# A change to a kernel

A Trainium2 kernel in Tile. Each change is traced through the code before it is run; then its result is given, and at the end why.

## The inputs

From the reference program:

~~~python
D_MODEL = 1024
BATCH = 1
SEQ = 512
DEPTH = 1
DEC_BATCH = 8
DEC_SEQ = 1
PAST_LEN = 256
PAGE_SIZE = 128
SSM_EXPAND = 2
D_INNER = SSM_EXPAND * D_MODEL
SSM_HEAD_DIM = 64
N_SSM_HEADS = D_INNER // SSM_HEAD_DIM
SSM_GROUPS = 4
SSM_STATE = 128
SSM_CONV = 4
CONV_DIM = D_INNER + 2 * SSM_GROUPS * SSM_STATE
SSD_CHUNK = 128
N_ATT_HEADS = 16
ATT_HEAD_DIM = 64
N_KV_HEADS = 4
Q_PER_KV = N_ATT_HEADS // N_KV_HEADS
ATT_WIDTH = N_ATT_HEADS * ATT_HEAD_DIM
ATT_SCALE = ATT_HEAD_DIM ** -0.5
ROPE_DIM = ATT_HEAD_DIM // 4
ROPE_THETA = 500000.0
CMP_LEN = 32
CMP_STRIDE = 16
CMP_HIDDEN = 2 * ATT_HEAD_DIM
SEL_LEN = 64
SEL_TOPK = 16
WINDOW = 512
Q_BLOCK = 128
N_KV_STREAMS = 4
N_KV_PROJ = 6
D_FF = 2816
FFN_CONV = 3
EPS = 1e-6
NEG = -1e30
BIG = 1e30
TINY = 1e-30
IN_SIZES = (D_INNER, CONV_DIM, N_SSM_HEADS, ATT_WIDTH, N_KV_PROJ * N_KV_HEADS * ATT_HEAD_DIM, 3 * N_ATT_HEADS, 2 * D_MODEL)
D_IN_PROJ = sum(IN_SIZES)
kernel_name = "hybrid_ssd_nsa_convffn_adaln_step"
~~~

The reference program's inputs, by name, type and shape:

~~~text
x_prompt: float32 [1, 512, 1024]
x_sample: float32 [8, 1, 1024]
c_prompt: float32 [1, 1024]
c_sample: float32 [8, 1024]
cache_nsa_kv: float32 [20, 128, 4, 4, 64]
page_table: int32 [8, 2]
cache_win_kv: float32 [8, 256, 2, 4, 64]
state_ssm: float32 [8, 32, 64, 128]
state_ssm_conv: float32 [8, 3, 3072]
state_ffn_conv: float32 [8, 2, 5632]
ada_w: float32 [1024, 6144]
ada_b: float32 [6144]
norm1_w: float32 [1024]
norm2_w: float32 [1024]
final_norm_w: float32 [1024]
w_in: float32 [1024, 9808]
ssm_conv_w: float32 [4, 3072]
ssm_conv_b: float32 [3072]
ssm_dt_bias: float32 [32]
ssm_A_log: float32 [32]
ssm_D: float32 [32]
ssm_norm_w: float32 [2048]
cmp_pe_k: float32 [32, 64]
cmp_w1_k: float32 [32, 64, 128]
cmp_w2_k: float32 [128, 64]
cmp_pe_v: float32 [32, 64]
cmp_w1_v: float32 [32, 64, 128]
cmp_w2_v: float32 [128, 64]
w_ssm_out: float32 [2048, 1024]
w_att_out: float32 [1024, 1024]
w_out: float32 [1024, 1024]
ffn_w_up: float32 [1024, 5632]
ffn_conv_w: float32 [3, 5632]
ffn_conv_b: float32 [5632]
ffn_w_down: float32 [2816, 1024]
~~~

## The kernel

This version passes the check below. Parts that the changes do not touch are left out, as marked.

~~~python
import numpy as np
import concourse.bacc as bacc
import concourse.bass as bass
import concourse.tile as tile
from concourse import mybir
from concourse.bass_utils import run_bass_kernel_spmd
F32 = mybir.dt.float32
F32R = mybir.dt.float32r
BF16 = mybir.dt.bfloat16
I32 = mybir.dt.int32
AF = mybir.ActivationFunctionType
ALU = mybir.AluOpType
AX = mybir.AxisListType
PSUM = bass.MemoryType.PSUM
DRAM = bass.MemoryType.DRAM
P = 128
DM = 1024
SEQ = 512
NB = 8
T = SEQ + NB
KD = DM // P
NF = 22
NPAGE = 20
PAST = 256
# ... lines 25 to 31 left out
    tiles = []
# ... lines 33 to 37 left out
    def add(name, cols):
        names.append(name)
        tiles.append(list(cols))
# ... lines 41 to 74 left out
F_CHUNKS = [(0, 8), (8, 8), (16, 6)]
# ... lines 76 to 94 left out
def layout(a):
# ... lines 96 to 112 left out
    dn = _tiled(a["ffn_w_down"])
    for i, (k0, nk) in enumerate(F_CHUNKS):
        r[f"w_dn{i}"] = np.ascontiguousarray(dn[:, :, k0:k0 + nk])
# ... lines 116 to 138 left out
    selh = np.zeros((32, 16, P), f)
    for t in range(16):
        selh[2 * t, t, :64] = 1
        selh[2 * t + 1, t, 64:] = 1
    r["selh"] = selh
# ... lines 144 to 202 left out
class Weights:
    def __init__(self, nc, pool, jobs, order, raws=3, parts=2):
        self.nc, self.pool, self.jobs, self.raws, self.parts = nc, pool, jobs, raws, parts
# ... lines 206 to 212 stand in the diff
            i = self.loaded
            src, nk, _ = self.jobs[self.order[i]]
            t = self.pool.tile([P, 1024], F32, name=f"wr{i}", tag="wr", bufs=self.raws)
            self.nc.sync.dma_start(t[:, :nk * P], src)
            self.raw[i] = t
# ... lines 218 to 229 stand in the diff
            hi = self.pool.tile([P, 1024], F32R, name=f"wh{i}", tag="wh", bufs=self.parts)
            lo = self.pool.tile([P, 1024], F32R, name=f"wl{i}", tag="wl", bufs=self.parts)
            self.nc.scalar.activation(hi[:, :n], raw[:, :n], AF.Copy)
# ... lines 233 to 238 stand in the diff
        self.ready += 1
        self.load()
    def get(self, key):
        i = self.taken
        if self.dry:
            self.order.append(key)
        assert self.order[i] == key, (self.order[i], key)
        if self.ready <= i:
            self.prepare()
        assert self.ready > i
# ... lines 249 to 256 stand in the diff
        self.order, self.plan, self.windows = order, plan, []
        self.dump = dump or (lambda name, ap: None)
        self.done = set()
        self.n = 0
    def t(self, pool, tag, shape, bufs=1, dt=F32):
        self.n += 1
        return pool.tile(list(shape), dt, name=f"{tag}_{self.n}", tag=tag, bufs=bufs)
    def ps_d(self):
        return self.t(self.ps, "d", [P, 1024], 2)
    def ps_s(self, tag="s"):
        return self.t(self.ps, tag, [P, 512], 4)
    def mm(self, out, l, r, start=True, stop=True):
        return self.nc.tensor.matmul(out, lhsT=l, rhs=r, start=start, stop=stop)
    def tt(self, out, a, b, op, eng=None):
        return (eng or self.nc.vector).tensor_tensor(out=out, in0=a, in1=b, op=op)
    def stt(self, out, a, s, b, op0, op1):
        return self.nc.vector.scalar_tensor_tensor(out=out, in0=a, scalar=s, in1=b, op0=op0, op1=op1)
    def ts(self, out, a, s1, s2=None, op0=ALU.mult, op1=None, eng=None):
        if s2 is None:
            return (eng or self.nc.vector).tensor_scalar(out=out, in0=a, scalar1=s1, scalar2=None, op0=op0)
        return (eng or self.nc.vector).tensor_scalar(out=out, in0=a, scalar1=s1, scalar2=s2, op0=op0, op1=op1)
    def act(self, out, a, func=AF.Copy, bias=None, scale=1.0, accum=None):
        kw = {}
        if bias is not None:
            kw["bias"] = bias
        if accum is not None:
            kw["accum_out"] = accum
        return self.nc.scalar.activation(out, a, func, scale=scale, **kw)
    def c(self, name, i=None, n=1):
        o, w = CONST_OFF[name]
        if i is None:
# ... lines 288 to 290 left out
    def bc(ap, axis, n):
        u = ap.unsqueeze(axis)
        s = list(u.shape)
        s[axis] = n
        return u.to_broadcast(s)
    def need(self, flag):
        while flag not in self.done:
            yield None
    def run(self, main, side=None):
# ... lines 300 to 303 left out
        alive = [main is not None, side is not None]
# ... lines 305 to 312 left out
        while any(alive):
            c = step(0) if alive[0] else 0.0
            blocked = c is None
            assert not blocked or alive[1], "the main stream waits for nothing"
            credit += (c or 0.0) * ratio
            while alive[1] and (credit > 0 or blocked or not alive[0]):
                d = step(1)
                if d is None:
                    assert alive[0] and not blocked, "both streams wait"
                    break
                credit -= d
                if blocked:
# ... lines 325 to 331 stand in the diff
            l = wh[:, k * P:k * P + m], wl[:, k * P:k * P + m]
            r = hi(k), lo(k)
            for j, (a, b) in enumerate(((0, 0), (0, 1), (1, 0))):
# ... lines 335 to 347 stand in the diff
        cp = self.cp
        self.cst = self.t(cp, "cst", [P, CONST_W])
        nc.sync.dma_start(self.cst, A["const"])
# ... lines 351 to 356 left out
    def ada(self, nb):
        d = self.ps_s()
        for kh in range(2):
            w = self.W.get(("ada", nb, kh))
            for k in range(4):
                q = k
# ... lines 363 to 369 stand in the diff
        yield 0.0
        d2 = self.ps_s()
        for i in range(2):
            self.mm(d2[:, i * 16:(i + 1) * 16], s[:, i * P:(i + 1) * P], self.c("sel9"))
        self.tt(self.mod[:, 2 * nb:2 * nb + 2, :], d2[:, 0:32].rearrange("p (a b) -> p a b", a=2),
                self.bc(self.c("ada_b", 2 * nb, 2), 2, 16), ALU.add)
        yield 400.0
    def rstd(self, src, width, out):
        self.act(out, src, AF.Ln, bias=self.c("eps"), scale=1.0 / width)
        self.act(out, out, AF.Exp, scale=-0.5)
    def colsum(self, d, src, start, stop):
        for c0, t0, n in ((OFF, 0, 512 - OFF), (512, 512 - OFF, T - 512 + OFF)):
            self.mm(d[:, c0:c0 + n], self.c("ones"), src[:, t0:t0 + n], start=start, stop=stop)
    def modulate(self, x, rstd_t, k, scale, shift, hi, lo):
        self.tt(x[:, k, :], x[:, k, :], rstd_t, ALU.mult)
    def phase_a(self):
        nc, A, cp = self.nc, self.A, self.cp
        with self.tc.tile_pool(name="pa", bufs=1) as pa:
# ... lines 388 to 390 left out
            self.W.load()
# ... lines 392 to 396 left out
            self.ts(self.sc, tn, 0.5)
# ... lines 398 to 410 left out
            def adas():
                for nb in range(8):
                    yield from self.ada(nb)
# ... lines 414 to 416 left out
            self.stt(a1, self.mod[:, 8:16, :], 1.0, self.bc(self.c("n1w"), 2, 16), ALU.add, ALU.mult)
# ... lines 418 to 420 left out
            self.h_hi = self.t(cp, "S16", [P, KD, T], 4, F32R)
            self.h_lo = self.t(cp, "S16", [P, KD, T], 4, F32R)
            for k in range(KD):
                self.ts(x[:, k, 0:SEQ], x[:, k, 0:SEQ], a1[:, k, 0:1], sh[:, k, 0:1], ALU.mult, ALU.add)
                self.act(self.h_hi[:, k, :], x[:, k, :])
                self.tt(self.h_lo[:, k, :], x[:, k, :], self.h_hi[:, k, :], ALU.subtract,
                        self.nc.gpsimd if k % 2 else None)
            self.dump("h", x)
    def setup_b(self):
        nc, A, cp, pb = self.nc, self.A, self.cp, self.pb
        self.convo = self.t(pb, "convo", [P, 24, 27])
        self.cwh = self.t(pb, "cwh", [P, 24, 4])
        self.ts(self.cwh, self.c("cw").rearrange("p (a b) -> p a b", a=24), 0.5)
        self.cbh = self.t(pb, "cbh", [P, 24])
        self.ts(self.cbh, self.c("cb"), 0.5)
# ... lines 436 to 440 left out
        g = nc.gpsimd
        for k in range(3):
            dst = self.cs_s if k == 0 else tmp
# ... lines 444 to 450 stand in the diff
        self.Y1 = self.t(cp, "S16", [P, KD, T], 4)
        self.SQ = self.t(cp, "SQ", [P, T])
        nc.gpsimd.memset(self.SQ, 0.0)
    def misc(self):
        nc, pb, cp = self.nc, self.pb, self.cp
        d = yield from self.in_tile(("misc", 0))
# ... lines 457 to 463 left out
        self.ts(ga, ga, 0.5, 0.5, ALU.mult, ALU.add)
        r = S("r")
        r = r[0:32]
        self.ts(r, x, 0.0, op0=ALU.max)
# ... lines 468 to 470 left out
        self.act(e, e, AF.Exp)
        u = S("u")
        u = u[0:32]
        self.ts(u, e, 1.0, op0=ALU.add)
# ... lines 475 to 479 left out
        self.ts(eq, u, 1.0, op0=ALU.is_equal)
        self.ts(u, u, 1.0, op0=ALU.subtract)
# ... lines 482 to 489 left out
        self.act(a, self.c("alog")[0:32], AF.Exp)
        self.ts(a, a, -1.0)
        dta = e
        self.ts(dta, dt, a)
        cs = x
        one = u
        nc.vector.memset(one, 1.0)
        for c in range(4):
            sl = slice(c * P, (c + 1) * P)
            nc.vector.tensor_tensor_scan(cs[:, sl], one[:, sl], dta[:, sl], 0.0, ALU.mult, ALU.add)
        for g in range(4):
            nc.sync.dma_start(self.dr_cs[g].rearrange("c r l -> r c l"),
                              cs[8 * g:8 * g + 8, 0:SEQ].rearrange("r (c l) -> r c l", c=4))
        yield 0.0
        ps = self.ps_s()
        ps = ps.rearrange("p (a c r) -> p a c r", a=4, c=4)
        for c in range(4):
            sl = slice(c * P, (c + 1) * P)
            nc.tensor.transpose(ps[:, 0, c, :], cs[:, sl], self.ident[0:32, 0:32])
            nc.tensor.transpose(ps[:, 1, c, :], dt[:, sl], self.ident[0:32, 0:32])
        self.ncs = self.t(pb, "ncs", [P, 4, 32])
        self.ts(self.ncs, ps[:, 0], -1.0)
# ... lines 512 to 516 left out
        self.act(sa[:, 1, :], dta[:, SEQ:T], AF.Exp)
        ps2 = self.ps_s()
        for t in range(16):
            self.mm(ps2[:, t * 16:(t + 1) * 16], self.selh[:, t, :], sa.rearrange("p a b -> p (a b)"))
# ... lines 521 to 523 left out
        ps3 = self.ps_s()
# ... lines 525 to 535 left out
        self.dump("cs", cs)
        self.done.add("dt")
        yield 500.0
    def conv_tile(self, name, i, dst):
        nc, pb = self.nc, self.pb
        d = yield from self.in_tile(name)
# ... lines 542 to 552 left out
    def z_tile(self, t, dst):
        pb = self.pb
        d = yield from self.in_tile(("z", t))
# ... lines 556 to 560 left out
    def group_in(self, g):
        pb = self.pb
        X = self.t(pb, "X", [P, 4, T], 2)
        BC = self.t(pb, "BC", [P, 2, T], 2)
        self.X[g], self.BC[g] = X, BC
        yield from self.conv_tile(("B", g), 16 + g, BC[:, 0, :])
        yield from self.conv_tile(("C", g), 20 + g, BC[:, 1, :])
        for t in range(4):
            yield from self.conv_tile(("x", 4 * g + t), 4 * g + t, X[:, t, :])
        self.done.add(("in", g))
    def group_z(self, g):
        Z = self.t(self.pb, "Z", [P, 4, T], 1)
        self.Z[g] = Z
        for t in range(4):
            yield from self.z_tile(4 * g + t, Z[:, t, :])
# ... lines 576 to 643 stand in the diff
                nc.vector.tensor_copy(Hn, pst3)
# ... lines 645 to 657 stand in the diff
        nc.sync.dma_start(self.A["o_ssmp"][g], H.rearrange("p r d -> p (r d)"))
        self.done.add(("ssd", g))
    def gate(self, g, yd, sl):
        nc, pb = self.nc, self.pb
        n = sl.stop - sl.start
        Z, Y = self.Z[g], self.Y[g]
        self.tt(yd, yd, Z[:, :, sl], ALU.mult)
        sq = self.t(pb, "sq", [P, 4, n], 1)
        self.act(sq, yd, AF.Square)
        self.tt(yd, yd, self.bc(self.c("snw", 4 * g, 4), 2, n), ALU.mult, nc.gpsimd)
        self.act(Y[:, 0, :, sl], yd)
        self.tt(Y[:, 1, :, sl], yd, Y[:, 0, :, sl], ALU.subtract)
        self.tt(sq[:, 0:2], sq[:, 0:2], sq[:, 2:4], ALU.add, nc.gpsimd)
        self.tt(sq[:, 0], sq[:, 0], sq[:, 1], ALU.add, nc.gpsimd)
        self.tt(self.SQ[:, sl], self.SQ[:, sl], sq[:, 0], ALU.add, nc.gpsimd)
    def ssm_step(self, g):
        nc, pb = self.nc, self.pb
        yield from self.need(("in", g))
        yield from self.need("dt")
        X, BC = self.X[g], self.BC[g]
        pq = self.ps_s()
        for j in range(2):
            nc.tensor.transpose(pq[0:NB, j * P:(j + 1) * P], BC[:, j, SEQ:T], self.ident)
# ... lines 681 to 689 stand in the diff
        ys = self.t(pb, "ys", [P, 4, NB], 2)
        yield 200.0
        st = {}
        def load(b):
            st[b] = self.t(pb, "st", [P, 4, P], 2)
            nc.sync.dma_start(st[b], self.A["sst"][g, b])
        load(0)
        for b in range(NB):
# ... lines 698 to 709 stand in the diff
        yd = self.t(pb, "yds", [P, 4, NB], 2)
        self.tt(yd, X[:, :, SEQ:T], self.bc(self.c("D", 4 * g, 4), 2, NB), ALU.mult, nc.gpsimd)
        self.tt(yd, yd, ys, ALU.add)
        self.gate(g, yd, slice(SEQ, T))
        self.dump(f"y{g}", self.Y[g])
        self.done.add(("ssm", g))
        yield 0.0
    def y1(self, g):
        yield from self.need(("ssm", g))
        Y = self.Y[g]
        for j in range(4):
            w = self.W.get(("so", g, j))
# ... lines 722 to 728 stand in the diff
                    self.tt(self.Y1[:, n, :], self.Y1[:, n, :], d[:, OFF:OFF + T], ALU.add)
        self.Y[g] = None
# ... lines 731 to 739 left out
    def cmp_tile(self, h):
        nc, pc = self.nc, self.pc
        d = yield from self.in_tile(("cmp", h))
# ... lines 743 to 755 left out
    def setup_c(self):
        nc, A, pc = self.nc, self.A, self.pc
        self.ropet = self.t(self.mid, "rope", [P, 2, T])
        nc.sync.dma_start(self.ropet, A["rope"])
        pg = self.t(self.mid, "page", [P, 16], dt=I32)
        nc.sync.dma_start(pg, A["page"][0].partition_broadcast(P))
        io = self.t(self.mid, "iota", [P, 16], dt=I32)
        nc.gpsimd.iota(io, [[0, 16]], base=0, channel_multiplier=1)
        self.idx = self.t(self.mid, "idx", [P, 16], dt=I32)
        self.stt(self.idx, pg, P, io, ALU.mult, ALU.add)
        mid = self.mid
        self.kc_hi = self.t(mid, "kc_hi", [P, 4, 32], dt=F32R)
        self.kc_lo = self.t(mid, "kc_lo", [P, 4, 32], dt=F32R)
        self.kc_s = self.t(mid, "kc_s", [P, 2, P])
        self.vc = self.t(mid, "vc", [P, 4, 2, P])
        nc.gpsimd.memset(self.vc, 0.0)
        self.vc_s = self.t(mid, "vc_s", [P, 4, 64])
        self.qs = self.t(mid, "qs", [P, 2, 2, P])
        nc.gpsimd.memset(self.qs, 0.0)
        self.kn = self.t(mid, "kn", [P, 2, 2, NB])
        self.vn = self.t(mid, "vn", [NB, 2, 4, 64])
# ... lines 777 to 780 left out
        nc, A, pc = self.nc, self.A, self.pc
# ... lines 782 to 792 left out
    def compress_s(self, j):
        nc, pc = self.nc, self.pc
        pb = self.ps_s(), self.ps_s()
        for half in range(2):
            w = self.W.get(("w1", j, half))
            o = pb[half].rearrange("p (h i n) -> p i h n", h=4, i=16)
            for i in range(8):
                self.mm(o, w[:, i * P:(i + 1) * P], self.KS[:, :, j, :, i:64:8], start=(i == 0), stop=(i == 7))
                yield 860.0
            self.W.drop(("w1", j, half))
        h1 = self.t(pc, "ch1", [P, 32, 16], 2)
        hs = self.t(pc, "chs", [P, 32, 16], 2)
        self.act(h1, pb[1].rearrange("p (x n) -> p x n", n=16))
        p0 = pb[0].rearrange("p (x n) -> p x n", n=16)
        nc.vector.tensor_copy(hs[:, :, 15:16], h1[:, :, 15:16])
        self.tt(hs[:, :, 0:15], p0[:, :, 0:15], h1[:, :, 1:16], ALU.add)
        self.HS[j] = hs
        yield 0.0
    def compress_p(self, j):
        nc, pc = self.nc, self.pc
        for h in range(4):
            yield from self.need(("cmp", h))
        pa = self.ps_s()
        pp = pa[:, 0:132].rearrange("p (h n) -> p h n", h=4)
        for half in range(2):
            w = self.W.get(("w1", j, half))
            for i in range(8):
                pr = half * 8 + i
                self.mm(pp, w[:, i * P:(i + 1) * P], self.KP[:, j, :, pr:pr + 257:8], start=(pr == 0), stop=(pr == 15))
                yield 220.0
            self.W.drop(("w1", j, half))
        hp = self.t(pc, "hp", [P, 2], 2)
        nc.vector.tensor_copy(hp[:, 0:1], pa[:, 32:33])
        self.ts(hp[:, 1:2], hp[:, 0:1], 0.5)
        tp = self.t(pc, "ctp", [P, 132], 1)
        up = self.t(pc, "cup", [P, 132], 1)
# ... lines 829 to 831 left out
        hs = self.HS[j]
        h1 = self.t(pc, "ch1", [P, 32, 16], 2)
        self.act(h1, hs, AF.Tanh, bias=hp[:, 1:2], scale=0.5)
        self.act(hs, hs, AF.Identity, bias=hp[:, 0:1])
# ... lines 836 to 865 left out
        nc, pc = self.nc, self.pc
# ... lines 867 to 914 left out
    def attend(self, h):
        nc, pc = self.nc, self.pc
# ... lines 917 to 982 left out
        def values(j, c, br):
            po = state[j]
# ... lines 985 to 990 left out
        for i in range(len(steps) + 2):
# ... lines 992 to 1004 left out
            if i >= 2:
                s = steps[i - 2]
                if s[3] == 1:
                    values(*s[:3])
                    cost += 264 * (s[1] + 1)
                    if s[1] == 3 and s[2] == 1:
                        po = state.pop(s[0])
# ... lines 1012 to 1017 left out
    def sample_attend(self):
        nc, A, pc = self.nc, self.A, self.pc
# ... lines 1020 to 1039 left out
        order = [(br, b) for br in range(2) for b in (0, 2, 4, 6, 1, 3, 5, 7)]
        PT = {}
        pss = [self.ps_s(), self.ps_s()]
        nxt = load_k(order[0][1], order[0][0])
        for i, (br, b) in enumerate(order):
            t = nxt
            if i + 1 < len(order):
                nxt = load_k(order[i + 1][1], order[i + 1][0])
# ... lines 1048 to 1062 left out
        for br in range(2):
            i = 0
            for c in range(2):
                for par in range(2):
                    self.mm(pcs[:, P + 8 * br:P + 8 * br + 8], self.qs[:, par, c, :], self.kn[:, br, c, :],
# ... lines 1068 to 1070 left out
        W = PAST + NB
        sm = self.t(pc, "ssm", [P, 3, 4])
        S = []
        for br in range(2):
            s = self.t(pc, "Q", [P, W], 8)
            self.act(s[:, 0:PAST], pss[br][:, 0:PAST])
            self.tt(s[:, PAST:W], pcs[:, P + 8 * br:P + 8 * br + 8], self.c("ms_new"), ALU.add)
            S.append((s, W))
# ... lines 1079 to 1081 left out
        for i, (s, n) in enumerate(S):
            nc.vector.tensor_reduce(sm[:, i, 0:1], s, AX.X, ALU.max, negate=True)
            self.act(s, s, AF.Exp, bias=sm[:, i, 0:1], accum=sm[:, i, 1:2])
            nc.vector.reciprocal(sm[:, i, 2:3], sm[:, i, 1:2])
            br = (1, 2, 0)[i]
            self.ts(s, s, sm[:, i, 2:3], self.gates_s[:, br:br + 1], ALU.mult, ALU.mult)
# ... lines 1088 to 1091 left out
        for br in range(2):
            s = S[br][0]
            p = self.ps_s()
            for k in range(2):
                nc.tensor.transpose(p[:, k * P:(k + 1) * P], s[:, k * P:(k + 1) * P], self.ident)
            nc.tensor.transpose(p[0:NB, 256:384], s[:, PAST:W], self.ident)
# ... lines 1098 to 1106 left out
        p = self.ps_s()
# ... lines 1108 to 1111 left out
        po = self.ps_s()
        self.mm(po[:, 0:256], tc_, self.vc_s.rearrange("p h d -> p (h d)"), True, False)
        for br in range(2):
            self.mm(po[:, 0:256], TR[br][1], self.vn[:, br].rearrange("p h d -> p (h d)"), False, False)
        nxt = load_v(order[0][1], order[0][0])
        for i, (br, b) in enumerate(order):
            v = nxt
            if i + 1 < len(order):
                nxt = load_v(order[i + 1][1], order[i + 1][0])
            par, qd = b % 2, b // 2
            for k in range(2):
                self.mm(po[32 * qd:32 * qd + 32, 0:256], TR[br][0][par][:, k, 32 * qd:32 * qd + 32], v[:, k, :],
# ... lines 1124 to 1126 left out
        self.tt(o, po[:, 0:256].rearrange("p (h d) -> p h d", h=4), self.bc(self.c("kvsel"), 2, 64), ALU.mult)
        y = self.t(pc, "sy", [P, 64])
        nc.vector.tensor_reduce(y, o.rearrange("p h d -> p d h"), AX.X, ALU.add)
        yield 0.0
        pt = self.ps_s()
        nc.tensor.transpose(pt[0:64, 0:P], y, self.ident)
        v = pt[0:64, 0:P].rearrange("p (b j q) -> p q j b", b=NB, q=2)
        for q in range(2):
            a = slice(64 * q, 64 * q + 64)
            self.act(self.att_hi[a, :, SEQ:T], v[:, q])
            self.tt(self.att_lo[a, :, SEQ:T], v[:, q], self.att_hi[a, :, SEQ:T], ALU.subtract)
        self.done.add("sample")
        yield 100.0
    def gate1(self, ns):
        for n in ns:
            d = yield from self.in_tile(("g1", n))
# ... lines 1143 to 1146 left out
    def gate2(self):
        g = self.t(self.pc, "K", [P, 4, T], 2)
        self.G2 = [g[:, n, :] for n in range(4)] + [self.t(self.pc, "Q", [P, T], 8) for n in range(4)]
        for n in range(KD):
            d = yield from self.in_tile(("g2", n))
# ... lines 1152 to 1157 left out
    def merge(self):
        nc, pc = self.nc, self.pc
        yield from self.need("sample")
        for h in range(4):
            yield from self.need(("attend", h))
# ... lines 1163 to 1169 stand in the diff
            b = self.t(pc, "R", [P, T], 2)
            self.stt(b, self.G2[n], 1.0, d[:, OFF:OFF + T], ALU.add, ALU.mult)
            self.tt(b, b, self.Y1[:, n, :], ALU.add)
            self.act(m_hi[:, n, :], b)
            self.tt(m_lo[:, n, :], b, m_hi[:, n, :], ALU.subtract)
        self.m_hi, self.m_lo = m_hi, m_lo
    def resid(self, x, n, d, gt, sq):
# ... lines 1177 to 1182 left out
        if sq is None:
# ... lines 1184 to 1193 left out
    def out_proj(self):
        g1 = self.t(self.pe, "g1h", [P, KD, 16])
        self.ts(g1, self.mod[:, 16:24, :], 0.5)
# ... lines 1197 to 1203 stand in the diff
        self.m_hi = self.m_lo = None
        d = self.ps_d()
        self.colsum(d, self.sq2, True, True)
# ... lines 1207 to 1209 left out
        self.stt(a, self.mod[:, 32:40, :], 1.0, self.bc(self.c("n2w"), 2, 16), ALU.add, ALU.mult)
        sh = self.mod[:, 24:32, :]
        self.h_hi = self.t(self.cp, "S16", [P, KD, T], 4, F32R)
        self.h_lo = self.t(self.cp, "S16", [P, KD, T], 4, F32R)
        for k in range(KD):
            v = self.t(pe, "e2", [P, T], 4)
            self.tt(v, self.x2[:, k, :], r, ALU.mult)
            self.ts(v[:, 0:SEQ], v[:, 0:SEQ], a[:, k, 0:1], sh[:, k, 0:1], ALU.mult, ALU.add)
            self.tt(v[:, SEQ:T], v[:, SEQ:T], a[:, k, 1:9], ALU.mult)
            self.tt(v[:, SEQ:T], v[:, SEQ:T], sh[:, k, 1:9], ALU.add)
            self.act(self.h_hi[:, k, :], v)
            self.tt(self.h_lo[:, k, :], v, self.h_hi[:, k, :], ALU.subtract, nc.gpsimd if k % 2 else None)
    def setup_f(self):
        nc, A, pf = self.nc, self.A, self.pf
        self.ffno = self.t(pf, "ffno", [P, 44, 18])
        fst = self.t(pf, "fst", [P, 44, 2, NB])
# ... lines 1226 to 1228 left out
        self.fw = self.t(pf, "fww", [P, 44, 3])
        fw = self.c("fw").rearrange("p (a b) -> p a b", a=44)
        self.ts(self.fw[:, 0:NF], fw[:, 0:NF], 0.5)
        nc.vector.tensor_copy(self.fw[:, NF:], fw[:, NF:])
        self.fbias = self.t(pf, "fbb", [P, 44])
        self.ts(self.fbias[:, 0:NF], self.c("fb", 0, NF), 0.5)
        nc.vector.tensor_copy(self.fbias[:, NF:], self.c("fb", NF, NF))
        self.fs = self.t(pf, "fs", [P, 44, NB])
        tmp = self.t(pf, "f2", [P, 44, NB], 5)
        self.tt(self.fs, fst[:, :, 0, :], self.bc(self.fw[:, :, 0], 2, NB), ALU.mult, g)
        self.tt(tmp, fst[:, :, 1, :], self.bc(self.fw[:, :, 1], 2, NB), ALU.mult, g)
        self.tt(self.fs, self.fs, tmp, ALU.add, g)
# ... lines 1241 to 1247 stand in the diff
        for k in (1, 0):
            s = 2 - k
            self.stt(a[:, s:SEQ], d[:, OFF:OFF + SEQ - s], self.fw[:, i, k:k + 1], a[:, s:SEQ], ALU.mult, ALU.add)
        self.tt(a[:, SEQ:T], a[:, SEQ:T], self.fs[:, i, :], ALU.add)
        return a
    def ffn_up(self, ci):
        pf, nc = self.pf, self.nc
        k0, nk = F_CHUNKS[ci]
        if ci % 2 == 0:
            fh = self.t(self.cp, "S16", [P, KD, T], 4, F32R)
            fl = self.t(self.cp, "S16", [P, KD, T], 4, F32R)
        else:
            fh = self.t(self.mid2, "M16", [P, KD, T], 1, F32R)
            fl = self.t(self.pe, "M16", [P, KD, T], 1, F32R)
        self.F[ci] = (fh, fl)
        for i in range(nk):
            a = yield from self.up_tile(k0 + i)
            th = self.t(pf, "f2", [P, T], 5)
            self.act(th, a, AF.Tanh)
            self.stt(a, th, 1.0, a, ALU.add, ALU.mult)
            b = yield from self.up_tile(NF + k0 + i)
            self.tt(a, a, b, ALU.mult)
            self.act(fh[:, i, :], a)
            self.tt(fl[:, i, :], a, fh[:, i, :], ALU.subtract)
    def ffn_down(self, ci):
        k0, nk = F_CHUNKS[ci]
        fh, fl = self.F[ci]
        g2 = self.mod[:, 40:48, :]
# ... lines 1276 to 1282 stand in the diff
        nc, pe = self.nc, self.pe
        d = self.ps_d()
        self.colsum(d, self.sq2, True, True)
# ... lines 1286 to 1291 left out
    def jobs(self):
        A = self.A
# ... lines 1294 to 1299 left out
        for g in range(4):
            for j in range(4):
                J["so", g, j] = A["w_so"][g, j].rearrange("p i k n -> p (i k n)"), 8, True
# ... lines 1303 to 1305 left out
        for key, nm, n in (("ao", "w_ao", KD), ("out", "w_out", KD), ("up", "w_up", 2 * NF)):
            for i in range(n):
                J[key, i] = A[nm][i].rearrange("p k n -> p (k n)"), KD, True
        for ci, (k0, nk) in enumerate(F_CHUNKS):
            for n in range(KD):
                J["dn", ci, n] = A[f"w_dn{ci}"][n].rearrange("p k n -> p (k n)"), nk, True
        return J
    def emit(self):
        nc, tc, A = self.nc, self.tc, self.A
        self.X, self.BC, self.Z, self.Y, self.Q, self.K, self.V, self.F, self.HS = ({} for _ in range(9))
        def seq(*gens):
            for g in gens:
                yield from g
        def mix(*gens):
            acc = [[0.0, i, g] for i, g in enumerate(gens)]
            while acc:
                acc.sort(key=lambda v: v[:2])
                for v in list(acc):
# ... lines 1324 to 1328 left out
                    if c is not None:
# ... lines 1330 to 1333 left out
                    yield None
        with tc.tile_pool(name="cp", bufs=1) as self.cp, tc.tile_pool(name="ps", bufs=1, space=PSUM) as self.ps, \
                tc.tile_pool(name="dr", bufs=1, space=DRAM) as self.dr:
# ... lines 1337 to 1343 stand in the diff
                    return seq(*[self.ada(nb) for nb in range(a, b)])
                def scan(g):
                    return mix(self.ssd(g), self.ssm_step(g))
                self.run(seq(self.misc(), self.group_in(0)), ada(8, 11))
                nc.sync.dma_start(A["o_wins"], A["win_rows"][:, 1:PAST, :])
                self.run(seq(self.group_z(0), self.group_in(1)), mix(scan(0), ada(11, 15)))
                self.run(seq(self.group_z(1), self.y1(0), self.group_in(2)), mix(scan(1), ada(15, 19)))
# ... lines 1351 to 1366 stand in the diff
                        self.run(seq(self.head_in(1), self.gate1(range(0, 2))), self.attend(0))
                        self.run(seq(self.head_in(2), self.gate1(range(2, 4))), self.attend(1))
# ... lines 1369 to 1381 stand in the diff
                                self.run(self.ffn_down(ci))
                            nc.sync.dma_start(A["o_ffn"], self.ffno)
                            self.final()
def _program(nc, shapes, dump=None, order=None, plan=None):
    A = {}
    for n, (s, d) in shapes.items():
        A[n] = nc.dram_tensor(n, s, mybir.dt.from_np(np.dtype(d)), kind="ExternalInput").ap()
    for n, s in OUT_SPEC.items():
        A[n] = nc.dram_tensor(n, s, F32, kind="ExternalOutput").ap()
    with tile.TileContext(nc) as tc:
        with tc.manual_schedule():
            e = Emit(nc, tc, A, dump and dump(nc), order, plan)
            e.emit()
    return e.W.order, e.windows
def build(nc, shapes, dump=None):
    def scratch():
        return bacc.Bacc("TRN2", target_bir_lowering=False, num_devices=1)
    _, plan = _program(scratch(), shapes)
    order, _ = _program(scratch(), shapes, plan=plan)
    _program(nc, shapes, dump, order, plan)
# ... lines 1402 to 1407 left out
~~~

## The check

Each version is built for the chip and then run in the instruction-level simulator with its race detector on. The run must end, and the outputs must be finite and agree with the reference within bounds. A version can fail by a data race, a semaphore race, a deadlock, NaN or inf, wrong values, a read of memory that it has not written, or a refusal by the build. The simulator fills memory that was never written with NaN and refuses most reads of bytes that still belong to an earlier tile. Tile gives a tile its slot at its first write; tiles of one tag take their slots in the order in which the code first writes them, while other ready work may be reordered; a deadlock over slots is found when the kernel is built. The race detector takes semaphore waits and drains, with what follows from them, as order. Queue order serves between TensorE's matmuls and transposes, except in the row-tile case below; on another engine it does not order a compute instruction's write after an earlier compute instruction's read, whatever the distance. It also counts as data races, when nothing orders them, two engines on one PSUM bank and 32-partition quadrant, reads included; two matmuls from different row tiles of one tiling mode into one bank and quadrant; and two Pool instructions in which different Q7 cores both read or both write the same 16 partitions, the cores being counted from each operand's start partition. A wait on an engine's compute instruction covers its earlier compute instructions. Most reads of SBUF or PSUM bytes last written under another tensor's name are refused, padding included.

## Change 1, to the kernel above

~~~diff
--- before.py
+++ after.py
@@ -206,7 +206,7 @@
         self.dry = order is None
         self.order = [] if self.dry else order
         self.loaded, self.ready, self.taken = 0, 0, 0
-        self.raw, self.out = {}, {}
+        self.raw, self.out, self.live = {}, {}, set()
         self.lo_engines = [nc.vector, nc.gpsimd]
     def load(self):
         while self.loaded < len(self.order) and len(self.raw) < self.raws:
@@ -218,12 +218,12 @@
             self.loaded += 1
     def prepare(self):
         i = self.ready
-        if i >= len(self.order) or i - self.taken >= self.parts - 1:
+        if i >= len(self.order):
             return
         self.load()
-        if i not in self.raw:
+        _, nk, split = self.jobs[self.order[i]]
+        if i not in self.raw or (split and len(self.live) >= self.parts):
             return
-        _, nk, split = self.jobs[self.order[i]]
         raw = self.raw[i]
         if split:
             n = nk * P
@@ -233,6 +233,7 @@
             eng = self.lo_engines[i % len(self.lo_engines)]
             eng.tensor_tensor(out=lo[:, :n], in0=raw[:, :n], in1=hi[:, :n], op=ALU.subtract)
             self.out[i] = (hi, lo)
+            self.live.add(self.order[i])
             del self.raw[i]
         else:
             self.out[i] = raw
@@ -249,8 +250,10 @@
         self.taken += 1
         return self.out.pop(i)
     def drop(self, key):
+        self.live.discard(key)
         for i in [i for i in self.raw if i < self.taken and self.order[i] == key]:
             del self.raw[i]
+        self.prepare()
 class Emit:
     def __init__(self, nc, tc, A, dump=None, order=None, plan=None):
         self.nc, self.tc, self.A = nc, tc, A
@@ -325,7 +328,7 @@
                     break
             credit = max(credit, -20000.0)
         self.windows.append(total[1] / total[0] if total[0] else 1.0)
-    def dense(self, w, nk, hi, lo, m=P):
+    def dense(self, key, w, nk, hi, lo, m=P):
         wh, wl = w
         d = self.ps_d()
         for k in range(nk):
@@ -335,13 +338,13 @@
                 for c0, t0, n in ((OFF, 0, 512 - OFF), (512, 512 - OFF, T - 512 + OFF)):
                     self.mm(d[:m, c0:c0 + n], l[a], r[b][:, t0:t0 + n], start=(k == 0 and j == 0),
                             stop=(k == nk - 1 and j == 2))
-            if k == nk // 2:
-                self.W.prepare()
+            if k == nk - 1 and key is not None:
+                self.W.drop(key)
             yield 665.0
         return d
     def in_tile(self, name):
         w = self.W.get(name)
-        d = yield from self.dense(w, KD, lambda k: self.h_hi[:, k, :], lambda k: self.h_lo[:, k, :])
+        d = yield from self.dense(name, w, KD, lambda k: self.h_hi[:, k, :], lambda k: self.h_lo[:, k, :])
         return d
     def setup(self):
         nc, A = self.nc, self.A
@@ -363,7 +366,6 @@
                 self.mm(d[32 * q:32 * q + 32, 0:256], self.sc[:, 4 * kh + k, :], w[:, k * 256:(k + 1) * 256],
                         start=(kh == 0), stop=(kh == 1))
             self.W.drop(("ada", nb, kh))
-            self.W.prepare()
             yield 520.0
         s = self.t(self.cp, "adas", [P, 256], 1)
         self.act(s, d[:, 0:256])
@@ -444,7 +446,7 @@
             self.tt(dst, cst[:, :, k, :], self.bc(self.cwh[:, :, k], 2, NB), ALU.mult, g)
             if k:
                 self.tt(self.cs_s, self.cs_s, tmp, ALU.add, g)
-        self.selh = self.t(pb, "bcb", [32, 16, P])
+        self.selh = self.t(pb, "X", [32, 16, P], 2)
         nc.sync.dma_start(self.selh, A["selh"])
         self.dr_cs = self.t(self.dr, "dr_cs", [4, 4, 8, P])
         self.dr_bc = self.t(self.dr, "dr_bc", [4, NB, 2, P])
@@ -576,68 +578,65 @@
         self.done.add(("z", g))
     def ssd(self, g):
         nc, pb = self.nc, self.pb
-        yield from self.need(("in", g))
         yield from self.need("dt")
-        X, B, C = self.X[g], self.BC[g][:, 0, :], self.BC[g][:, 1, :]
         hs = slice(8 * g, 8 * g + 8)
-        def load_cs(c):
-            t = self.t(pb, "csb", [P, 8, P], 1)
-            nc.sync.dma_start(t, self.dr_cs[g, c].rearrange("r l -> (r l)").partition_broadcast(P)
-                              .rearrange("p (r l) -> p r l", r=8))
-            return t
-        nxt = load_cs(0)
-        H = None
-        for c in range(4):
+        cs, ex, prep = {}, {}, {}
+        def load(c):
+            cs[c] = self.t(pb, "csb", [P, 8, P], 1)
+            nc.sync.dma_start(cs[c].rearrange("p r l -> p (r l)"),
+                              self.dr_cs[g, c].rearrange("r l -> (r l)").partition_broadcast(P))
+            if c:
+                ex[c] = self.t(pb, "csx", [P, 4, P], 2)
+                for q in range(2):
+                    nc.sync.dma_start(ex[c][64 * q:64 * q + 64],
+                                      self.dr_cs[g, c].rearrange("(t q) l -> q t l", q=2)[q].partition_broadcast(64))
+        def ahead(c):
             sl = slice(c * P, (c + 1) * P)
-            csb = nxt
-            E = [self.t(pb, "E", [P, 4, P], 3) for _ in range(2)]
-            for r in range(8):
-                self.ts(E[r // 4][:, r % 4, :], csb[:, r, :], self.ncs[:, c, 8 * g + r:8 * g + r + 1], 0.0, ALU.add, ALU.min)
-            for i in range(2):
-                self.act(E[i], E[i], AF.Exp)
-            if c:
-                CE = [self.t(pb, "CE", [P, 4, P], 2) for _ in range(2)]
-                for i in range(2):
-                    self.act(CE[i], csb[:, 4 * i:4 * i + 4, :], AF.Exp)
-            dd = self.t(pb, "dd", [P, 2, 8], 2)
-            self.tt(dd[:, 0, :], csb[:, :, P - 1], self.ncs[:, c, hs], ALU.add, nc.gpsimd)
-            self.act(dd[:, 0, :], dd[:, 0, :], AF.Exp)
-            self.act(dd[:, 1, :], csb[:, :, P - 1], AF.Exp)
-            if c < 3:
-                nxt = load_cs(c + 1)
+            csb = cs.pop(c)
             px = self.ps_s()
             for t in range(4):
                 nc.tensor.transpose(px[:, t * P:(t + 1) * P], X[:, t, sl], self.ident)
             pq = self.ps_s()
             nc.tensor.transpose(pq[:, 0:P], B[:, sl], self.ident)
             self.mm(pq[:, P:2 * P], B[:, sl], C[:, sl])
+            dd = self.t(pb, "dd", [P, 2, 8], 2)
+            self.tt(dd[:, 0, :], csb[:, :, P - 1], self.ncs[:, c, hs], ALU.add, nc.gpsimd)
+            self.act(dd[:, 0, :], dd[:, 0, :], AF.Exp)
+            self.act(dd[:, 1, :], csb[:, :, P - 1], AF.Exp)
+            E = [self.t(pb, "E", [P, 4, P], 4) for _ in range(2)]
+            for i in range(2):
+                for r in range(4 * i, 4 * i + 4):
+                    self.ts(E[i][:, r % 4, :], csb[:, r, :], self.ncs[:, c, 8 * g + r:8 * g + r + 1], 0.0, ALU.add, ALU.min)
+                self.act(E[i], E[i], AF.Exp)
+            if c:
+                self.act(ex[c], ex[c], AF.Exp)
+            if c < 3:
+                load(c + 1)
             xdt = self.t(pb, "xdt", [P, 8, 64], 2)
             self.tt(xdt, px.rearrange("p (r d) -> p r d", r=8), self.bc(self.dtT[:, c, hs], 2, 64), ALU.mult)
             bt = self.t(pb, "bt", [P, P], 2)
             self.act(bt, pq[:, 0:P])
             cbm = self.t(pb, "cbm", [P, P], 1)
             self.tt(cbm, pq[:, P:2 * P], self.c("tri"), ALU.mult)
-            xdd = self.t(pb, "xdd", [P, 8, 64], 1)
+            xdd = self.t(pb, "xdd", [P, 8, 64], 2)
             self.tt(xdd, xdt, self.bc(dd[:, 0, :], 2, 64), ALU.mult, nc.gpsimd)
             for i in range(2):
                 self.tt(E[i], E[i], self.bc(cbm, 1, 4), ALU.mult)
-                if c:
-                    self.tt(CE[i], CE[i], self.bc(C[:, sl], 1, 4), ALU.mult, nc.gpsimd)
-            yield 4000.0
+            prep[c] = E, dd, xdt, xdd, bt
+        load(0)
+        yield from self.need(("in", g))
+        X, B, C = self.X[g], self.BC[g][:, 0, :], self.BC[g][:, 1, :]
+        ahead(0)
+        yield 4000.0
+        H = None
+        for c in range(4):
+            sl = slice(c * P, (c + 1) * P)
+            if c < 3:
+                ahead(c + 1)
+                yield 4000.0
+            E, dd, xdt, xdd, bt = prep.pop(c)
             pst = self.ps_s()
             self.mm(pst, bt, xdd.rearrange("p r d -> p (r d)"))
-            yield 1500.0
-            py = self.ps_s()
-            py = py.rearrange("p (t l) -> p t l", t=4)
-            for t in range(4):
-                for q in range(2):
-                    r = 2 * t + q
-                    self.mm(py[64 * q:64 * q + 64, t, :], xdt[:, r, :], E[r // 4][:, r % 4, :], stop=(c == 0))
-                if c:
-                    for q in range(2):
-                        r = 2 * t + q
-                        self.mm(py[64 * q:64 * q + 64, t, :], H[:, r, :], CE[r // 4][:, r % 4, :], start=False)
-                yield 800.0 if c else 400.0
             Hn = self.t(pb, "H", [P, 8, 64], 2)
             pst3 = pst.rearrange("p (r d) -> p r d", r=8)
             if c == 0:
@@ -645,13 +644,30 @@
             else:
                 self.tt(Hn, H, self.bc(dd[:, 1, :], 2, 64), ALU.mult, nc.gpsimd)
                 self.tt(Hn, Hn, pst3, ALU.add)
+            yield 1000.0
+            py = self.ps_s()
+            py = py.rearrange("p (t l) -> p t l", t=4)
+            if c:
+                po = self.ps_s()
+                po = po.rearrange("p (t l) -> p t l", t=4)
+            for t in range(4):
+                for q in range(2):
+                    r = 2 * t + q
+                    self.mm(py[64 * q:64 * q + 64, t, :], xdt[:, r, :], E[r // 4][:, r % 4, :])
+                if c:
+                    self.mm(po[:, t, :], H[:, 2 * t:2 * t + 2, :].rearrange("p r d -> p (r d)"), C[:, sl])
+                yield 500.0
             H = Hn
             if c == 0:
                 yield from self.need(("z", g))
                 yield from self.need(("yfree", g))
                 self.Y[g] = self.t(self.cp, "S16", [P, 2, 4, T], 4, F32R)
-            yd = self.t(pb, "yd", [P, 4, P], 1)
+            yd = self.t(pb, "yd", [P, 4, P], 2)
             self.tt(yd, X[:, :, sl], self.bc(self.c("D", 4 * g, 4), 2, P), ALU.mult, nc.gpsimd)
+            if c:
+                e = ex.pop(c)
+                self.tt(e, e, po, ALU.mult)
+                self.tt(yd, yd, e, ALU.add, nc.gpsimd)
             self.tt(yd, yd, py, ALU.add)
             self.gate(g, yd, sl)
             yield 2000.0
@@ -681,9 +697,12 @@
         b8 = self.t(pb, "b8", [NB, 2, P], 1)
         nc.vector.tensor_copy(b8, pq[0:NB, 0:2 * P].rearrange("p (j n) -> p j n", j=2))
         nc.sync.dma_start(self.dr_bc[g], b8)
-        bcb = self.t(pb, "bcb", [P, NB, 2, P], 1)
-        nc.sync.dma_start(bcb.rearrange("p b j n -> p (b j n)"),
-                          self.dr_bc[g].rearrange("b j n -> (b j n)").partition_broadcast(P))
+        def load_bc(i):
+            t = self.t(pb, "bcb", [P, 2, 2, P], 2)
+            nc.sync.dma_start(t.rearrange("p b j n -> p (b j n)"),
+                              self.dr_bc[g, 2 * i:2 * i + 2].rearrange("b j n -> (b j n)").partition_broadcast(P))
+            return t
+        bcn = load_bc(0)
         xd = self.t(pb, "xd", [P, 4, NB], 2)
         ts = slice(4 * g, 4 * g + 4)
         self.tt(xd, X[:, :, SEQ:T], self.dts[:, ts, 0, :], ALU.mult, nc.gpsimd)
@@ -698,12 +717,16 @@
             if b + 1 < NB:
                 load(b + 1)
             s = st.pop(b)
+            if b % 2 == 0:
+                bcb = bcn
+                if b < NB - 2:
+                    bcn = load_bc(b // 2 + 1)
             o = self.t(pb, "so", [P, 4, P], 1)
             self.tt(s, s, self.bc(self.dts[:, ts, 1, b], 2, P), ALU.mult, nc.gpsimd)
-            self.tt(o, self.bc(xd[:, :, b], 2, P), self.bc(bcb[:, b, 0, :], 1, 4), ALU.mult)
+            self.tt(o, self.bc(xd[:, :, b], 2, P), self.bc(bcb[:, b % 2, 0, :], 1, 4), ALU.mult)
             self.tt(s, s, o, ALU.add)
             nc.sync.dma_start(self.A["o_ssms"][g, b], s)
-            self.tt(o, s, self.bc(bcb[:, b, 1, :], 1, 4), ALU.mult, nc.gpsimd)
+            self.tt(o, s, self.bc(bcb[:, b % 2, 1, :], 1, 4), ALU.mult, nc.gpsimd)
             nc.vector.tensor_reduce(ys[:, :, b], o, AX.X, ALU.add)
             yield 3500.0
         yield from self.need(("ssd", g))
@@ -722,7 +745,7 @@
             for i in range(2):
                 n = 2 * j + i
                 ww = tuple(v[:, i * 512:(i + 1) * 512] for v in w)
-                d = yield from self.dense(ww, 4, lambda k: Y[:, 0, k, :], lambda k: Y[:, 1, k, :])
+                d = yield from self.dense(("so", g, j) if i else None, ww, 4, lambda k: Y[:, 0, k, :], lambda k: Y[:, 1, k, :])
                 if g == 0:
                     self.act(self.Y1[:, n, :], d[:, OFF:OFF + T])
                 else:
@@ -1163,7 +1186,7 @@
         m_hi = m_lo = None
         for n in range(KD):
             w = self.W.get(("ao", n))
-            d = yield from self.dense(w, KD, lambda k: self.att_hi[:, k, :], lambda k: self.att_lo[:, k, :])
+            d = yield from self.dense(("ao", n), w, KD, lambda k: self.att_hi[:, k, :], lambda k: self.att_lo[:, k, :])
             if n == 0:
                 m_hi = self.t(self.cp, "S16", [P, KD, T], 4, F32R)
                 m_lo = self.t(self.cp, "S16", [P, KD, T], 4, F32R)
@@ -1197,7 +1220,7 @@
         self.sq2 = self.t(self.pe, "sq2", [P, T])
         for n in range(KD):
             w = self.W.get(("out", n))
-            d = yield from self.dense(w, KD, lambda k: self.m_hi[:, k, :], lambda k: self.m_lo[:, k, :])
+            d = yield from self.dense(("out", n), w, KD, lambda k: self.m_hi[:, k, :], lambda k: self.m_lo[:, k, :])
             self.resid(self.x2, n, d, g1, self.sq2)
     def norm2(self):
         nc, pe = self.nc, self.pe
@@ -1241,7 +1264,7 @@
     def up_tile(self, i):
         nc, pf = self.nc, self.pf
         w = self.W.get(("up", i))
-        d = yield from self.dense(w, KD, lambda k: self.h_hi[:, k, :], lambda k: self.h_lo[:, k, :])
+        d = yield from self.dense(("up", i), w, KD, lambda k: self.h_hi[:, k, :], lambda k: self.h_lo[:, k, :])
         nc.vector.tensor_copy(self.ffno[:, i, 8:18], d[:, OFF + 510:OFF + T])
         a = self.t(pf, "f2", [P, T], 5)
         self.act(a, d[:, OFF:OFF + T], AF.Identity, bias=self.fbias[:, i:i + 1], scale=self.fw[:, i, 2:3])
@@ -1276,7 +1299,7 @@
         last = ci == len(F_CHUNKS) - 1
         for n in range(KD):
             w = self.W.get(("dn", ci, n))
-            d = yield from self.dense(w, nk, lambda k: fh[:, k, :], lambda k: fl[:, k, :])
+            d = yield from self.dense(("dn", ci, n), w, nk, lambda k: fh[:, k, :], lambda k: fl[:, k, :])
             self.resid(self.x2, n, d, g2, self.sq2 if last else None)
         self.F[ci] = None
     def final(self):
@@ -1337,7 +1360,7 @@
             self.W = Weights(nc, self.cp, self.jobs(), self.order)
             self.setup()
             self.phase_a()
-            with tc.tile_pool(name="pb", bufs=1) as self.pb:
+            with tc.tile_pool(name="pb", bufs=1, reuse_waits="tile") as self.pb:
                 self.setup_b()
                 self.done.add(("yfree", 0))
                 def ada(a, b):
@@ -1351,16 +1374,16 @@
                 self.run(seq(self.group_z(2), self.y1(1), self.group_in(3)), mix(scan(2), ada(19, 23)))
                 self.run(seq(self.group_z(3), self.y1(2)), mix(scan(3), ada(23, 24)))
                 nc.sync.dma_start(A["o_conv"], self.convo)
-            with tc.tile_pool(name="mid", bufs=1) as self.mid:
-                with tc.tile_pool(name="pc0", bufs=1) as self.pc:
+            with tc.tile_pool(name="mid", bufs=1, reuse_waits="tile") as self.mid:
+                with tc.tile_pool(name="pc0", bufs=1, reuse_waits="tile") as self.pc:
                     self.setup_c()
                     self.setup_cmp()
                     self.run(seq(*[self.cmp_tile(h) for h in range(4)], self.y1(3)),
                              seq(self.compress_s(0), self.compress_s(1), self.compress_p(0), self.compress_p(1)))
                     self.ssm_rstd()
                     self.dump("Y1", self.Y1)
-                with tc.tile_pool(name="mid2", bufs=1) as self.mid2:
-                    with tc.tile_pool(name="pc1", bufs=1) as self.pc:
+                with tc.tile_pool(name="mid2", bufs=1, reuse_waits="tile") as self.mid2:
+                    with tc.tile_pool(name="pc1", bufs=1, reuse_waits="tile") as self.pc:
                         self.att_hi = self.t(self.cp, "S16", [P, KD, T], 4, F32R)
                         self.att_lo = self.t(self.mid2, "M16", [P, KD, T], 1, F32R)
                         self.run(self.head_in(0))
@@ -1369,13 +1392,13 @@
                         self.run(seq(self.head_in(3), self.gate1(range(4, 6))), self.attend(2))
                         self.run(seq(self.gate1(range(6, 8)), self.gate2()), seq(self.attend(3), self.sample_attend()))
                         self.run(self.merge())
-                    with tc.tile_pool(name="pe", bufs=1) as self.pe:
+                    with tc.tile_pool(name="pe", bufs=1, reuse_waits="tile") as self.pe:
                         self.x2 = self.t(self.pe, "x2", [P, KD, T])
                         nc.sync.dma_start(self.x2, A["xT"])
                         self.run(self.out_proj())
                         self.norm2()
                         self.dump("x2", self.x2)
-                        with tc.tile_pool(name="pf", bufs=1) as self.pf:
+                        with tc.tile_pool(name="pf", bufs=1, reuse_waits="tile") as self.pf:
                             self.setup_f()
                             for ci in range(len(F_CHUNKS)):
                                 self.run(self.ffn_up(ci))
~~~

### Trace

1. Hunks in order.
 - `Weights`: a `live` set bounds split preparations to `parts`=2. `prepare` drops the `i - self.taken` bound. `drop` discards the key and calls `prepare`. Tags `wr` (3), `wh`, `wl` (2).
 - `dense` takes a key and drops it after the last k. Callers `in_tile`, `y1`, `merge`, `out_proj`, `up_tile`, `ffn_down` pass keys; `ada` loses its `prepare`.
 - `selh` moves from tag `bcb` to tag `X` (2).
 - `ssd` is rebuilt: `load(c)`, `ahead(c)`, tags `csb` 1, `csx` 2 (new), `E` 4, `xdd` 2, `yd` 2; `CE` goes; PSUM tile `po` is added under `s` (4).
 - `ssm_step`: `bcb` becomes [P,2,2,P] with 2 buffers.
 - Pools `pb`, `mid`, `pc0`, `mid2`, `pc1`, `pe`, `pf` get `reuse_waits="tile"`.

2. Weights: can `get` meet `assert self.ready > i`? Only split keys are bounded. The printed `dense` users belong to the main stream, one at a time, and each drops before its last yield, so a main `get` finds only untaken keys in `live`. If `ready == i`, every prepared key has been taken, hence dropped, and `live` is empty. Non-split keys need only a raw tile. `compress_s` holds one over yields, which leaves two of the three raws for item i. The assert holds.

3. Is `wh` rewritten before its readers? `self.W.drop(key)` stands after the six matmuls of k = nk-1, so the third `hi` tile is first written after the oldest tile's last reader in the code. In `y1` the key is passed only for i=1, after both halves. Those slots turn over in order. In the dry pass `prepare` returns at `i >= len(self.order)`, so the order is recorded as before.

4. `selh` under `X`: 16*128*4 = 8192 bytes, against 4*520*4 = 8320 for X, so the slot size stays. `misc` emits its `selh` matmuls before `group_in(0)`. Then selh and X[0] hold the two slots, and X[1] follows selh's last reader. X[2] is written in the run beside `scan(1)`, after `scan(0)` is complete. This is in order.

5. Space in `pb`: `bcb` 8192 -> 2*2048 (-4096), `E` +2048, `xdd` +2048, `yd` +2048, `CE` -4096, `csx` +4096. The net is +2048 bytes per partition. The pool total is left out, so no sum can be formed.

6. `ssd` arithmetic. `ex[c][64*q:64*q+64]` gets rows r = 2t+q, so partition half q and column block t match `py`. `po[:, t, :]` uses H heads 2t and 2t+1 as 128 stationary columns, so output partition 64q+d is head 2t+q. `e*po` then gives exp(cs)·(C·H), as `CE` gave through the accumulation. `self.tt(e, e, po, ALU.mult)` has one PSUM input on VectorE, and the following GpSimd add is SBUF only. Matmuls into `py` now all start and stop alone; the Trainium skill's PSUM page says a first matmul clears bits, not data, so earlier columns survive. Values agree.

7. PSUM tag `s`: `py` and `po` span yields, an `ada` tile spans two, and `ssm_step`'s `pq` or the `px`/`pq`/`pst` group comes at other points. In `ahead` px and pq are both read before the yield, and `pst` before `yield 1000.0`. With py, po and ada's d live, one slot is left, for ssm_step's `pq`. Four suffice on the printed lines.

8. Slots of the lookahead, by trip.
 - `E` 4: E0 (two), E1 (two); at c=1 `ahead(2)` reuses E0, whose matmuls were written at c=0. `xdt`, `xdd`, `bt` 2: likewise.
 - `dd` 2: dd2 takes dd0, whose last read is in `ahead(0)`; dd1 is used at c=1 and replaced in `ahead(3)` at c=2.
 - `csb` 1: `load(c + 1)` stands after the last csb read in `ahead(c)`.

9. `csx` 2: are two enough?
 - before the loop: `ahead(0)` calls `load(1)`: ex1 is written. One live.
 - c=0: `ahead(1)` runs `self.act(ex[c], ex[c], AF.Exp)` on ex1, then `load(2)`: ex2. Two live. Nothing pops, since `if c:` guards it.
 - c=1: `ahead(2)` comes first. It exponentiates ex2, then `if c < 3: load(c + 1)` gives `load(3)`, whose `nc.sync.dma_start(ex[c][64 * q:64 * q + 64], ...)` is the first write of ex3. ex1 is still live: `e = ex.pop(c)`, `self.tt(e, e, po, ALU.mult)` and `self.tt(yd, yd, e, ...)` come at the end of trip c=1, after the 4000, 1000 and 4*500 yields.
 Three tiles meet two slots. The first write of ex3 needs ex1's slot, whose last readers are written later.

10. Could reordering rescue this? ex1's readers do not read ex3, so a scheduler that puts the ex3 DMA aside could go on. The program, however, is traced under `with tc.manual_schedule():`, and the code keeps written order elsewhere: `need(("yfree", g))` before taking an `S16` slot, and `live` before taking a `wh` slot. If written order holds on each queue, SP stops at ex3. Behind it wait `st` loads of `ssm_step` (`load(b + 1)`, one per 3500 of cost in the same `mix`) and weight loads. The VectorE products on `st`, written before `self.tt(e, e, po, ...)` in trip c=1, then wait on SP, VectorE never reaches ex1's reader, and the circle closes. It comes with `scan(0)`.

11. `bcb` 2: at b=0 `bcb` = pair 0 and pair 1 is loaded; at b=2 pair 2 takes pair 0's slot after b=1's last read; at b=4 pair 3 is loaded; at b=6 none. `b % 2` indexes within the pair. Correct.

12. `yd` 2, one per trip, and `H` 2 (H and Hn): fine. What `reuse_waits="tile"` does inside the builder is not printed.

13. Weighing: the one fault found is `csx`, three live tiles for two buffers, in every group at c=1. It does not depend on timing if written order is kept. The remaining doubt is whether the scheduler may defer that DMA, plus the unseen `pb` total. Forecast: the build reports a deadlock over the slot of ex3.

Verdict before the run: it deadlocks (chance of passing: 24 in 100).

### Result

The version deadlocked.

~~~text
DeadlockException: Deadlock detected!
Tile csx_189_1585 (needed by I-1586, InstDMACopy from kernel.py::591) is waiting for a slot of tag 'csx' of pool 'pb' (bufs=2); all of that tag's slots are held by csx_113_972, csx_156_1307.
If the tiles on a line above must be live at the same time, raise bufs= for their tag or give some of them another tag.
  line 1428, in kernel: build(nc, {n: (a.shape, a.dtype) for n, a in arrays.items()})
  line 1422, in build: _, plan = _program(scratch(), shapes)
  line 1414, in _program: with tile.TileContext(nc) as tc:
~~~

## Trying a fix

Step 9 found this fault: `csx_189_1585` is its ex3, and `csx_113_972` and `csx_156_1307` are ex1 and ex2, which hold both slots of `bufs=2`. A repair must write ex3 after ex1's last reader. Moving that load costs no space, unlike a third buffer in `pb`, whose total is unprinted.

~~~diff
--- before.py
+++ after.py
@@ -586,9 +586,9 @@
             nc.sync.dma_start(cs[c].rearrange("p r l -> p (r l)"),
                               self.dr_cs[g, c].rearrange("r l -> (r l)").partition_broadcast(P))
-            if c:
-                ex[c] = self.t(pb, "csx", [P, 4, P], 2)
-                for q in range(2):
-                    nc.sync.dma_start(ex[c][64 * q:64 * q + 64],
-                                      self.dr_cs[g, c].rearrange("(t q) l -> q t l", q=2)[q].partition_broadcast(64))
+        def extra(c):
+            ex[c] = self.t(pb, "csx", [P, 4, P], 2)
+            for q in range(2):
+                nc.sync.dma_start(ex[c][64 * q:64 * q + 64],
+                                  self.dr_cs[g, c].rearrange("(t q) l -> q t l", q=2)[q].partition_broadcast(64))
         def ahead(c):
             sl = slice(c * P, (c + 1) * P)
@@ -625,4 +625,5 @@
             prep[c] = E, dd, xdt, xdd, bt
         load(0)
+        extra(1)
         yield from self.need(("in", g))
         X, B, C = self.X[g], self.BC[g][:, 0, :], self.BC[g][:, 1, :]
@@ -669,4 +670,6 @@
                 self.tt(e, e, po, ALU.mult)
                 self.tt(yd, yd, e, ALU.add, nc.gpsimd)
+            if c < 2:
+                extra(c + 2)
             self.tt(yd, yd, py, ALU.add)
             self.gate(g, yd, sl)
~~~

ex1 is loaded before the loop, ex2 at the end of trip 0, and ex3 at the end of trip 1 after both readers of ex1. At most two `csx` tiles are live, and each load precedes its `Exp`. No space is added. The moved DMA can hold later SP loads, but its wait is on instructions already written. The main doubt is a fault in the later passes or pools that the deadlock hid. Chance of passing: 77 in 100.

The patched version passed the check.

The patched version passed: the deadlock over `csx` is gone, and the feared later fault did not show; it was not run on a chip. The patch cures the fault with two buffers and the lookahead kept. It gives up some prefetch distance: ex2 and ex3 are loaded at the ends of trips 0 and 1, so ex2, which already had a free slot, moves too. A third `csx` buffer is another possible mend, untested against the unprinted `pb` total, so the try's sentence that a repair must write ex3 after ex1's last reader holds only while there are two buffers.

## Why change 1 failed

A tile's first write needs a free slot of its tag. Both were held here, ex1's last readers are written after the first write of ex3, and the build did not order them ahead of it. The order comes from `ssd`, where trip c runs `ahead(c + 1)` before its own body and the prefetch inside it reaches one tile further. Before the change `CE` was filled and read within one trip, two tiles for two buffers, so no `CE` tile outlived the trip that made it.

On a chip. The build stops while the instructions are being ordered, so no program exists and nothing reaches a chip.

The trace in hindsight. Step 9 decided it, and the message confirms its count. One detail of step 10 is false: the product on the `st` tile, `self.tt(s, s, self.bc(self.dts[:, ts, 1, b], 2, P), ALU.mult, nc.gpsimd)`, runs on GpSimd, and what VectorE does on that tile is the add `self.tt(s, s, o, ALU.add)`. The forecast does not hang on it.

Step 10's open doubt, whether the ex3 DMA could be put aside, is settled: the build reports the deadlock. Its particular circle through the `st` loads and VectorE was inferred; the message names only the `csx` slots.

Steps 5 and 12 rested on unprinted things, the `pb` total and the meaning of `reuse_waits="tile"`; the patched version keeps that argument and these buffer counts and passes, so neither fails the check there.

To carry over. When a loop is turned into a lookahead, count for each tag the tiles first written before the oldest one's last reader in written order, including those allocated by a prefetch called inside the lookahead, and compare that with its buffers. A count above the buffers deadlocks where all of the tag's slots are held and none of the holders' last readers can be ordered before the write that waits for a slot.
